# A change to a kernel

A Trainium2 kernel in Tile. Each change is traced through the code before it is run; then its result is given, and at the end why.

## The inputs

From the reference program:

~~~python
D_MODEL = 2048
BATCH = 1
SEQ = 512
DEPTH = 1
MIX_WIDTH = D_MODEL
CONV_WIDTH = MIX_WIDTH // 2
RWKV_WIDTH = MIX_WIDTH - CONV_WIDTH
HEAD_DIM = 64
N_RWKV_HEADS = RWKV_WIDTH // HEAD_DIM
N_CONV_GROUPS = CONV_WIDTH // HEAD_DIM
CONV_KERNEL = 31
DECAY_LORA = 96
ICLR_LORA = 96
GATE_LORA = 256
D_FF = ((8 * D_MODEL + 767) // 768) * 256
RMS_EPS = 1e-6
CONV_GN_EPS = 1e-5
RWKV_GN_EPS = 64e-5
N_MOD = 6
CONV_COLS = 2 * CONV_WIDTH
RWKV_COLS = 3 * RWKV_WIDTH + DECAY_LORA + ICLR_LORA + GATE_LORA
IN_COLS = CONV_COLS + RWKV_COLS
kernel_name = "hymba_style_conv_rwkv7_adaln_block"
_first_inputs = setup_inputs
_narrow_inputs = setup_inputs
~~~

The reference program's inputs, by name, type and shape:

~~~text
x: float32 [1, 512, 2048]
c: float32 [1, 2048]
w_ada: float32 [1, 2048, 12288]
b_ada: float32 [1, 12288]
norm1_g: float32 [1, 2048]
w_in: float32 [1, 2048, 5568]
tshift_mu: float32 [1, 3520]
conv_w: float32 [1, 31, 1024]
conv_b: float32 [1, 1024]
conv_gn_g: float32 [1, 1024]
conv_gn_b: float32 [1, 1024]
w0: float32 [1, 1024]
w_w2: float32 [1, 96, 1024]
a0: float32 [1, 1024]
a_w2: float32 [1, 96, 1024]
g_w2: float32 [1, 256, 1024]
k_k: float32 [1, 1024]
k_a: float32 [1, 1024]
r_k: float32 [1, 16, 64]
lnx_g: float32 [1, 1024]
lnx_b: float32 [1, 1024]
w_out: float32 [1, 2048, 2048]
norm2_g: float32 [1, 2048]
w_ff1: float32 [1, 2048, 5632]
w_ff3: float32 [1, 2048, 5632]
w_ff2: float32 [1, 5632, 2048]
norm_f_g: float32 [2048]
~~~

## The kernel

This version passes the check below. Parts that the changes do not touch are left out, as marked.

~~~python
import math
from contextlib import ExitStack
import concourse.bass as bass
import concourse.tile as tile
from concourse import mybir
from concourse._compat import with_exitstack
F32 = mybir.dt.float32
F32R = mybir.dt.float32r
AF = mybir.ActivationFunctionType
ALU = mybir.AluOpType
AX = mybir.AxisListType
PSUM = bass.MemoryType.PSUM
DRAM = bass.MemoryType.DRAM
P = 128
T = 512
D = 2048
KB = D // P
NT = T // P
CW = 1024
NB = CW // P
C = 64
NC = T // C
DFF = 5632
NF = DFF // P
TAPS = 31
# ... lines 26 to 30 left out
class Block:
    def __init__(self, ctx, tc, ins, out):
        self.ctx, self.tc, self.nc = ctx, tc, tc.nc
        self.i = ins
        self.out = out
        e = ctx.enter_context
        self.const = e(tc.tile_pool(name="const", bufs=1))
        self.act = e(tc.tile_pool(name="act", bufs=1))
        self.ps = e(tc.tile_pool(name="ps", bufs=1, space=PSUM))
        self.dram = e(tc.tile_pool(name="spill", bufs=1, space=DRAM))
    def acc(self):
        return self.ps.tile([P, 512], F32, name="acc", bufs=3)
    def row_acc(self):
        if self.rowp is not None:
            return self.rowp.tile([P, 512], F32, name="row", bufs=5)
# ... lines 46 to 51 stand in the diff
    def g2(self):
        return self.bg.tile([P, 512], F32, name="g2", bufs=1)
    def mm(self, out, lhsT, rhs, start, stop):
        self.nc.tensor.matmul(out, lhsT=lhsT, rhs=rhs, start=start, stop=stop, skip_group_check=True)
    def mm3(self, out, wh, wl, xh, xl, start, stop):
        self.mm(out, wh, xh, start, False)
        self.mm(out, wh, xl, False, False)
        self.mm(out, wl, xh, False, stop)
    def split(self, hi, lo, x):
        self.nc.scalar.copy(out=hi, in_=x)
        self.nc.vector.tensor_tensor(out=lo, in0=x, in1=hi.bitcast(F32), op=ALU.subtract)
    def setup(self):
# ... lines 64 to 68 left out
        self.ident = cp.tile([P, P], F32, name="ident")
        g.memset(self.ident, 0.0)
        g.affine_select(out=self.ident, in_=self.ident, pattern=[[-1, P]], compare_op=ALU.not_equal,
                        fill=1.0, base=0, channel_multiplier=1)
        self.cols_head()
        self.bo = cp.tile([P, P], F32, name="bo")
# ... lines 75 to 82 left out
        for h in range(2):
            for q in range(2):
                g.affine_select(out=self.gm[h * 64:(h + 1) * 64, q], in_=self.gm[h * 64:(h + 1) * 64, q],
                                pattern=[[1, C]], compare_op=ALU.is_ge if q else ALU.is_gt,
                                fill=0.0, base=0, channel_multiplier=-1)
        self.bd = cp.tile([P, 4, 16], F32, name="bd")
        g.memset(self.bd, 1.0)
        for h in range(2):
            v = self.bd[h * 64:(h + 1) * 64]
            g.affine_select(out=v, in_=v, pattern=[[-16, 4], [0, 16]], compare_op=ALU.is_ge,
                            fill=0.0, base=0, channel_multiplier=1)
            g.affine_select(out=v, in_=v, pattern=[[16, 4], [0, 16]], compare_op=ALU.is_ge,
                            fill=0.0, base=15, channel_multiplier=-1)
        self.m16 = cp.tile([P, 4, 16], F32, name="m16")
        g.memset(self.m16, 0.0)
        g.tensor_copy(out=self.m16[:, 1], in_=self.bd[:, 0])
        g.tensor_copy(out=self.m16[:, 3], in_=self.bd[:, 2])
        self.rmask = cp.tile([P, NC, C], F32, name="rmask")
        g.memset(self.rmask, 1.0)
        g.memset(self.rmask[:, :, 0:1], 0.0)
# ... lines 103 to 109 stand in the diff
        rows = tmp.enter_context(self.tc.tile_pool(name="rows", bufs=1)).tile([P, P], F32, name="rows")
        nc.gpsimd.memset(rows, 0.0)
        at, where = 0, {}
        for dst, ap in parts:
            n, w = ap.shape
            nc.sync.dma_start(out=rows[at:at + n, 0:w], in_=ap)
            where[dst] = (at, n)
            at += n
        pt = self.aux()
        nc.tensor.transpose(out=pt[:, 0:P], in_=rows, identity=self.ident)
        cols = self.const.tile([P, P], F32, name=name)
        nc.vector.tensor_copy(out=cols, in_=pt[:, 0:P])
        tmp.close()
        return {k: cols[:, a:a + n] for k, (a, n) in where.items()}
    def cols_head(self):
        i = self.i
        r = lambda ap: ap.rearrange("a (n p) -> (a n) p", p=P)
        self.col = {}
        self.col.update(self.columns("colA", [
            ("c", r(i["c"])), ("b_ada", r(i["b_ada"])), ("norm1_g", r(i["norm1_g"]))]))
        sc = self.const.tile([P, KB], F32, name="sc")
        self.fn(sc, self.col["c"], AF.Silu)
        self.sc = sc
    def cols_rest(self):
        i, nc = self.i, self.nc
        r = lambda ap: ap.rearrange("a (n p) -> (a n) p", p=P)
        mu = i["tshift_mu"]
        lo = 3 * CW
        parts = [("mu", r(mu[:, 0:lo])), ("mu_w", mu[:, lo:lo + 96]), ("mu_a", mu[:, lo + 96:lo + 192]),
                 ("mu_g", r(mu[:, lo + 192:lo + 448]))]
        for n in ("norm2_g", "conv_b", "conv_gn_g", "conv_gn_b", "w0", "a0", "k_k", "k_a", "lnx_g", "lnx_b"):
            parts.append((n, r(i[n])))
        parts.append(("r_k", i["r_k"].rearrange("a (n two) p -> (a n) (two p)", two=2)))
        self.col.update(self.columns("colB", parts))
        cw = i["conv_w"].rearrange("a t (n p) -> (a t n) p", p=P)
        half = 16 * NB
        a = self.columns("colC", [("w", cw[0:half])])["w"]
        b = self.columns("colD", [("w", cw[half:])])["w"]
        self.tap = lambda t, n: (a if t < 16 else b)[:, (t % 16) * NB + n:(t % 16) * NB + n + 1]
        nmu = 28
        at = self.col["mu"]
        om = self.const.tile([P, 28], F32, name="om")
        for k, s, n in (("mu", 0, 24), ("mu_w", 24, 1), ("mu_a", 25, 1), ("mu_g", 26, 2)):
            nc.vector.tensor_scalar(out=om[:, s:s + n], in0=self.col[k], scalar1=-1.0, scalar2=1.0,
                                    op0=ALU.mult, op1=ALU.add)
            self.col["om" + k[2:]] = om[:, s:s + n]
        oka = self.const.tile([P, NB], F32, name="oka")
        nc.vector.tensor_scalar(out=oka, in0=self.col["k_a"], scalar1=-1.0, scalar2=1.0,
                                op0=ALU.mult, op1=ALU.add)
        self.col["ok_a"] = oka
    SETS = {AF.Exp: "exp_and_others", AF.Ln: "natural_log",
            AF.Sigmoid: "sigmoid_and_others", AF.Tanh: "sigmoid_and_others",
            AF.Silu: "silu_and_others", AF.Sqrt: "sqrt_and_others"}
    def fn(self, out, in_, func, **kw):
        name = self.SETS[func]
        nc, tc = self.nc, self.tc
        with ExitStack() as st:
            if self.last_fn is not None:
                st.enter_context(tc.issue_after(self.last_fn))
            if name != self.table:
                self.last_fn = nc.scalar.preload_act_table_set(name).ins
# ... lines 171 to 177 stand in the diff
                                   in_=w[:, col:col + P].rearrange("(k p) c -> p k c", p=P))
        def step(j, hi, lo):
            if j == 0:
                u["acc"] = self.acc()
# ... lines 182 to 213 stand in the diff
            self.split(h, l, p[1][:, q * 512:(q + 1) * 512])
            p[2].append(h)
            p[3].append(l)
        for _ in range(2):
            fetch()
# ... lines 219 to 232 stand in the diff
        self.nc.vector.scalar_tensor_tensor(out=out[:, 1:T], in0=ps[0:n, 0:T - 1], scalar=mu[0:n],
                                            in1=out[:, 1:T], op0=ALU.mult, op1=ALU.add)
    def xh_tile(self):
        return self.act.tile([P, T], F32R, name="xh", bufs=KB)
    def xl_tile(self):
        return self.act.tile([P, T], F32R, name="xl", bufs=KB)
    def rstd_tokens(self, ss, out):
        nc = self.nc
        self.fn(out, ss, AF.Sqrt, scale=1.0 / D, bias=self.bias[:, 5:6])
        nc.vector.reciprocal(out=out, in_=out)
        t = self.const.tile(list(out.shape), F32, name="newton", bufs=2)
        nc.vector.tensor_scalar(out=t, in0=ss, scalar1=-0.5 / D, scalar2=-0.5e-6, op0=ALU.mult, op1=ALU.add)
        nc.vector.tensor_tensor(out=t, in0=t, in1=out, op=ALU.mult)
        nc.vector.tensor_tensor(out=t, in0=t, in1=out, op=ALU.mult)
        nc.vector.scalar_tensor_tensor(out=out, in0=t, scalar=1.5, in1=out, op0=ALU.add, op1=ALU.mult)
    def rstd_rows(self, pool, x, junk):
        nc = self.nc
        ss = pool.tile([P, 4], F32, name="ss", bufs=4)
        for j in range(2):
            nc.scalar.activation(out=junk[j], in_=x[:, j * 1024:(j + 1) * 1024], func=AF.Square,
                                 accum_out=ss[:, j:j + 1])
        nc.vector.tensor_tensor(out=ss[:, 2:3], in0=ss[:, 0:1], in1=ss[:, 1:2], op=ALU.add)
        self.rstd_tokens(ss[:, 2:3], ss[:, 3:4])
        return ss[:, 3:4]
    def head(self):
# ... lines 258 to 260 left out
        G = 2
        W = G * P
        NW = LORA + 3 * P
        starts = [0, 96, 192, 320, LORA, LORA + P, LORA + 2 * P]
        with self.tc.tile_pool(name="head", bufs=1) as hp:
            big = lambda: hp.tile([P, D], F32, name="wa", bufs=7)
            load = {}
            def loads(g):
                for part in (1, 0):
                    for half in range(2):
                        wa = big()
# ... lines 272 to 276 left out
            def loads_in(g):
                wi = hp.tile([P, G, NW], F32, name="wi", bufs=2)
                rows = i["w_in"][0, g * W:(g + 1) * W, :].rearrange("(k p) c -> p k c", p=P)
# ... lines 280 to 290 left out
            sq = hp.tile([P, NT], F32, name="sq")
            rs = hp.tile([P, NT], F32, name="rs")
# ... lines 293 to 300 left out
            xn = []
            for k in range(KB):
                pt = self.acc()
                for t in range(NT):
                    nc.tensor.transpose(out=pt[:, t * P:(t + 1) * P], in_=xs[t][:, k * P:(k + 1) * P],
                                        identity=self.ident)
                xk = hp.tile([P, T], F32, name="xn", bufs=KB)
# ... lines 308 to 314 left out
            accs = [self.acc() for _ in range(3)] + [self.bg.tile([P, 512], F32, name=n, bufs=1)
# ... lines 316 to 333 left out
            def make_h(g, sh, md):
                col = self.gg()
# ... lines 336 to 339 left out
                ks = slice(g * G, (g + 1) * G)
                v.tensor_tensor(out=s1[:, 0:G], in0=col[:, 0:G], in1=b_ada[:, ks], op=ALU.add)
                v.tensor_tensor(out=s1[:, G:], in0=col[:, G:2 * G], in1=bsc[:, ks], op=ALU.add)
                v.tensor_tensor(out=s1[:, G:], in0=s1[:, G:], in1=self.col["norm1_g"][:, ks], op=ALU.mult)
                for j in range(G):
                    k = g * G + j
                    v.tensor_scalar(out=xn[k], in0=xn[k], scalar1=s1[:, G + j:G + j + 1], scalar2=s1[:, j:j + 1],
                                    op0=ALU.mult, op1=ALU.add)
                    h, l = self.xh_tile(), self.xl_tile()
                    self.split(h, l, xn[k])
                    self.xh.append(h)
                    self.xl.append(l)
            def weights(g):
                out = []
                for j in range(G):
                    wh = hp.tile([P, NW], F32R, name="wih", bufs=2)
                    wl = hp.tile([P, NW], F32R, name="wil", bufs=2)
                    self.split(wh, wl, load[g][:, j])
                    out.append((wh, wl))
                return out
            def main(g, ws):
                for j in range(G):
                    k = g * G + j
                    wh, wl = ws[j]
                    for a, s in zip(accs, starts):
# ... lines 365 to 370 stand in the diff
                    loads_in(g + 1)
                make_h(g, *m)
                ws = weights(g)
                if g + 1 < NG:
                    m = mods(g + 1)
                main(g, ws)
            self.lora(accs[:4])
        return accs[4:]
    def lora(self, ps):
        nc, c = self.nc, self.col
        cp = self.const
        self.th = cp.tile([P, T], F32, name="th")
        self.xa = cp.tile([P, T], F32, name="xa")
        self.sg = [cp.tile([P, T], F32, name=f"sg{j}") for j in range(2)]
        self.shift(self.th[0:96], ps[0], c["mu_w"], c["om_w"])
        self.fn(self.th[0:96], self.th[0:96], AF.Tanh)
        self.shift(self.xa[0:96], ps[1], c["mu_a"], c["om_a"])
        for j in range(2):
            self.shift(self.sg[j], ps[2 + j], c["mu_g"][:, j:j + 1], c["om_g"][:, j:j + 1])
            self.fn(self.sg[j], self.sg[j], AF.Sigmoid)
    def rwkv_in(self, b, name, ps):
        c, k = self.col, "rkv".index(name)
        t = self.rp.tile([P, T], F32, name=name, bufs=2 if name == "v" else 1)
# ... lines 394 to 400 stand in the diff
        r, k, vv = (self.rkv[n] for n in "rkv")
        one = lambda n: c[n][:, b:b + 1]
        cs = slice(b * P, (b + 1) * P)
        ch = lambda t: t.rearrange("p (n c) -> p n c", c=C)
        A, B = slice(0, 64), slice(64, 128)
        l1 = rp.tile([P, 2, P], F32, name="l1")
        nc.sync.dma_start(out=l1[0:96, 0], in_=i["w_w2"][0, :, cs])
        nc.sync.dma_start(out=l1[0:96, 1], in_=i["a_w2"][0, :, cs])
        l2 = rp.tile([P, 2, P], F32, name="l2", bufs=2)
        nc.sync.dma_start(out=l2, in_=i["g_w2"][0, :, cs].rearrange("(k p) c -> p k c", p=P))
        yield
        za = self.aux()
        self.mm(za, l1[0:96, 1], self.xa[0:96], True, True)
        a = rp.tile([P, T], F32, name="a")
        self.fn(a, za, AF.Sigmoid, bias=one("a0"))
# ... lines 416 to 431 stand in the diff
        self.fn(pe_[:, :, 1:C + 1], ch(L), AF.Exp, scale=-DECAY)
# ... lines 433 to 440 stand in the diff
        kn = rp.tile([P, T], F32, name="kn")
        v.scalar_tensor_tensor(out=kn, in0=k, scalar=one("k_k"), in1=rn, op0=ALU.mult, op1=ALU.mult)
        ar = rp.tile([P, NC, 2, C], F32, name="ar", bufs=2)
        bk = rp.tile([P, NC, 3, C], F32, name="bk")
        v.scalar_tensor_tensor(out=ar[:, :, 0], in0=ch(kn), scalar=-1.0, in1=pe_[:, :, 0:C],
                               op0=ALU.mult, op1=ALU.mult)
        yield
        v.tensor_tensor(out=kn, in0=kn, in1=a, op=ALU.mult)
        v.tensor_tensor(out=bk[:, :, 0], in0=ch(kn), in1=ch(pi), op=ALU.mult)
        s.copy(out=bk[64:P, :, 2], in_=bk[64:P, :, 0])
        yield
        mp = ch(self.gg())
        for n in range(NC):
            self.mm(mp[A, n], bk[A, n, 0], ar[A, n, 0], True, True)
            self.mm(mp[B, n], bk[B, n, 0], ar[B, n, 0], True, True)
            if n == NC // 2 - 1:
                yield
        M = rp.tile([P, NC, C], F32, name="M")
        mask = lambda q: self.gm[:, q:q + 1].broadcast_to([P, NC, C])
        v.tensor_tensor(out=M, in0=mp, in1=mask(0), op=ALU.mult)
        X = {}
# ... lines 462 to 477 left out
        for _ in inv:
            yield
        self.scans.append((b, vv, ar, bk, pe_, bv, l2, X["x"]))
    def inverse(self, M, res):
        nc, rp = self.nc, self.rp
# ... lines 483 to 495 left out
        lane = rp.tile([64, 16, 16], F32, name="lane")
# ... lines 497 to 503 left out
        tmp = rp.tile([64, 16, 16], F32, name="tmp16")
# ... lines 505 to 514 left out
        xt = rp.tile([64, 16, 16], F32, name="tmp16")
        s.copy(out=xt, in_=x.rearrange("l c i -> l i c"))
        out = []
        for src, nm, nb in ((x, "D16", 2), (xt, "T16", 1)):
            d = rp.tile([P, NC, 16], F32, name="dd", bufs=2)
            d1 = self.dram.tile([NC, P, 16], F32, name=nm + "d", bufs=2)
# ... lines 521 to 543 left out
        s.copy(out=w1, in_=wp)
# ... lines 545 to 553 left out
        for n in range(NC):
            for h in (0, 64):
                lo, hi = slice(h, h + 32), slice(h + 32, h + 64)
                self.mm(p[hi, n, 0:32], M[lo, n, 32:64], t16[lo, n, 0:32], True, True)
        for h in (0, 64):
            hi = slice(h + 32, h + 64)
            (s.copy if h else v.tensor_copy)(out=w2[hi], in_=p[hi, :, 0:32])
        yield
        for n in range(NC):
            for h in (0, 64):
                lo, hi = slice(h, h + 32), slice(h + 32, h + 64)
                self.mm(p[lo, n, 32:64], w2[hi, n], d16[hi, n, 32:64], True, True)
        for h in (0, 64):
            lo = slice(h, h + 32)
            (s.copy if h else v.tensor_copy)(out=d16[lo, :, 32:64], in_=p[lo, :, 32:64])
        res["x"] = d16
        yield
    def rwkv_scan(self, b, vv, ar, bk, pe_, bv, l2, X):
        nc, c, rp = self.nc, self.col, self.rp
        s, v, pe = nc.scalar, nc.vector, nc.tensor
        one = lambda n: c[n][:, b:b + 1]
        ch = lambda t: t.rearrange("p (n c) -> p n c", c=C)
        f = lambda t: t.rearrange("p a c -> p (a c)")
        A, B = slice(0, 64), slice(64, 128)
        mask = lambda q: self.gm[:, q:q + 1].broadcast_to([P, NC, C])
        UV = rp.tile([P, NC, 2, C], F32, name="UV")
        vp = ch(self.g2())
        for n in range(NC):
            tk = slice(n * C, (n + 1) * C)
            self.mm(vp[B, n], vv[A, tk], self.cen[A, A], True, True)
            self.mm(vp[A, n], vv[B, tk], self.cen[B, B], True, True)
# ... lines 585 to 591 stand in the diff
            self.mm(npp[A, n], bk[B, n, 1], ar[B, n, 0], True, True)
        v.tensor_tensor(out=ch(N), in0=npp, in1=mask(0), op=ALU.mult)
        N = ch(N)
        yield
        bkT = rp.tile([P, 2, NC, C], F32, name="bkT")
        for h, (hs, k0) in enumerate(((A, 0), (B, 1))):
            tp = ch(self.g2())
            for n in range(NC):
                pe.transpose(out=tp[:, n], in_=f(bk[hs, n, k0:k0 + 2]), identity=self.ident[hs, hs])
            s.copy(out=bkT[:, h], in_=tp)
            yield
        Q = rp.tile([P, 2, NC, C], F32, name="Q")
        for h, (hs, top, bot) in enumerate(((A, 0, 1), (B, 1, 0))):
            qp = ch(self.g2())
            for n in range(NC):
                self.mm(qp[A, n], bk[hs, n, top], ar[hs, n, 1], True, True)
                self.mm(qp[B, n], bk[hs, n, bot], ar[hs, n, 1], True, True)
            v.tensor_tensor(out=Q[:, h], in0=qp, in1=mask(1), op=ALU.mult)
            yield
        nvp = ch(self.g2())
        for n in range(NC):
            self.mm(nvp[A, n], N[B, n], UV[B, n, 0], True, True)
            self.mm(nvp[B, n], N[A, n], UV[A, n, 1], True, True)
        NV = rp.tile([P, NC, C], F32, name="NV")
        s.copy(out=NV, in_=nvp)
# ... lines 617 to 619 left out
        for n in range(NC):
# ... lines 621 to 632 left out
            s.copy(out=UV[B, n, 1], in_=fp[B, C:2 * C])
            tk = slice(n * C, (n + 1) * C)
            if S is not None:
                self.mm(Y[A, tk], S[A], ar[A, n, 1], True, False)
                self.mm(Y[B, tk], S[B], ar[B, n, 1], True, False)
            yield
            if n < NC - 1:
                self.mm(fp[A, 2 * C:3 * C], bkT[:, 0, n], UV[:, n, 0], True, True)
                self.mm(fp[B, 2 * C:3 * C], bkT[:, 1, n], UV[:, n, 1], True, True)
                Sn = rp.tile([P, C], F32, name="S", bufs=2)
                pc = pe_[:, n, C:C + 1]
                if S is None:
                    v.tensor_scalar(out=Sn, in0=fp[:, 2 * C:3 * C], scalar1=pc, scalar2=None, op0=ALU.mult)
                else:
                    v.scalar_tensor_tensor(out=Sn, in0=fp[:, 2 * C:3 * C], scalar=pc, in1=Sp,
                                           op0=ALU.mult, op1=ALU.add)
            self.mm(Y[A, tk], UV[:, n, 0], Q[:, 0, n], S is None, True)
            self.mm(Y[B, tk], UV[:, n, 1], Q[:, 1, n], S is None, True)
            if n < NC - 1:
                S = Sn
                if n < NC - 2:
# ... lines 654 to 660 stand in the diff
        self.mm(var, self.bo, y2, True, True)
# ... lines 662 to 668 stand in the diff
        for j in range(2):
# ... lines 670 to 686 stand in the diff
        s, v = nc.scalar, nc.vector
        one = lambda n: c[n][:, b:b + 1]
        y = [rp.tile([P, T], F32, name=f"cy{j}") for j in range(2)]
        v.tensor_scalar(out=y[0], in0=u[:, 0:T], scalar1=self.tap(0, b), scalar2=one("conv_b"),
                        op0=ALU.mult, op1=ALU.add)
        v.tensor_scalar(out=y[1], in0=u[:, 1:1 + T], scalar1=self.tap(1, b), scalar2=None, op0=ALU.mult)
        for t in range(2, TAPS):
            v.scalar_tensor_tensor(out=y[t % 2], in0=u[:, t:t + T], scalar=self.tap(t, b), in1=y[t % 2],
                                   op0=ALU.mult, op1=ALU.add)
            if t % 2:
                yield
        v.tensor_tensor(out=y[0], in0=y[0], in1=y[1], op=ALU.add)
        yield
        yc = self.aux()
        self.mm(yc, self.cen, y[0], True, True)
        yield
        s.copy(out=y[0], in_=yc)
        s.activation(out=y[1], in_=y[0], func=AF.Square)
        yield
        var = self.aux()
        self.mm(var, self.bo, y[1], True, True)
# ... lines 708 to 722 stand in the diff
            wa = self.w.tile([P, 512], F32, name="wa", bufs=3)
            nc.sync.dma_start(out=wa, in_=self.i["w_ada"][0, r * P:(r + 1) * P, c0:c0 + 512])
            return wa
        was = [load(0), load(1)]
        yield
        yield
        for r in range(KB):
            if r + 2 < KB:
                was.append(load(r + 2))
            nc.vector.scalar_tensor_tensor(out=acc, in0=was[r], scalar=self.sc[:, r:r + 1],
                                           in1=acc, op0=ALU.mult, op1=ALU.add)
            yield
# ... lines 735 to 899 stand in the diff
_INS = ["x", "c", "w_ada", "b_ada", "norm1_g", "w_in", "tshift_mu", "conv_w", "conv_b", "conv_gn_g",
        "conv_gn_b", "w0", "w_w2", "a0", "a_w2", "g_w2", "k_k", "k_a", "r_k", "lnx_g", "lnx_b", "w_out",
        "norm2_g", "w_ff1", "w_ff3", "w_ff2", "norm_f_g"]
def kernel(**inputs):
    import numpy as _np
    import concourse.bacc as _bacc
    import concourse.tile as _tile
    from concourse import mybir as _mybir
    from concourse.bass_utils import run_bass_kernel_spmd as _run
    nc = _bacc.Bacc("TRN2", target_bir_lowering=False, num_devices=1)
    arrays, args = {}, {}
    for name in _INS:
        a = _np.ascontiguousarray(inputs[name])
        arrays[f"in_{name}_dram"] = a
        args[name] = nc.dram_tensor(f"in_{name}_dram", a.shape, _mybir.dt.from_np(a.dtype), kind="ExternalInput").ap()
    out = nc.dram_tensor("out_0_dram", (1, T, D), F32, kind="ExternalOutput").ap()
# ... lines 916 to 919 left out
~~~

## The check

Each version is built for the chip and then run in the instruction-level simulator with its race detector on. The run must end, and the outputs must be finite and agree with the reference within bounds. A version can fail by a data race, a semaphore race, a deadlock, NaN or inf, wrong values, a read of memory that it has not written, or a refusal by the build. The simulator fills memory that was never written with NaN and refuses most reads of bytes that still belong to an earlier tile. Tile gives a tile its slot at its first write; tiles of one tag take their slots in the order in which the code first writes them, while other ready work may be reordered; a deadlock over slots is found when the kernel is built. The race detector takes semaphore waits and drains, with what follows from them, as order. Queue order serves between TensorE's matmuls and transposes, except in the row-tile case below; on another engine it does not order a compute instruction's write after an earlier compute instruction's read, whatever the distance. It also counts as data races, when nothing orders them, two engines on one PSUM bank and 32-partition quadrant, reads included; two matmuls from different row tiles of one tiling mode into one bank and quadrant; and two Pool instructions in which different Q7 cores both read or both write the same 16 partitions, the cores being counted from each operand's start partition. A wait on an engine's compute instruction covers its earlier compute instructions. Most reads of SBUF or PSUM bytes last written under another tensor's name are refused, padding included.

## Change 1, to the kernel above

~~~diff
--- before.py
+++ after.py
@@ -46,6 +46,8 @@
         self.nrow += 1
         return self.gg() if self.nrow % 4 == 0 else self.acc()
     def aux(self):
+        if self.rowp is not None:
+            return self.row_acc()
         return self.bg.tile([P, 512], F32, name="ee", bufs=1)
     def gg(self):
         return self.bg.tile([P, 512], F32, name="gg", bufs=1)
@@ -103,7 +105,6 @@
         self.bias = cp.tile([P, 8], F32, name="bias")
         for j, v in enumerate((1e-24 * LN_SCALE, -1e-24, 0.5 * math.log(LN_SCALE), 64e-5, 1e-5, 1e-6)):
             g.memset(self.bias[:, j:j + 1], v)
-        self.cols_rest()
     def columns(self, name, parts):
         nc = self.nc
         tmp = ExitStack()
@@ -171,7 +172,7 @@
                 self.table = name
             with tc.issue_after(self.last_fn):
                 self.last_fn = nc.scalar.activation(out=out, in_=in_, func=func, **kw).ins
-    def col_unit(self, w, col, xh, xl, done):
+    def col_unit(self, w, col, xh, xl, done, before=None, stepped=None):
         u = {}
         def load(ws):
             self.nc.sync.dma_start(out=ws.rearrange("p (k c) -> p k c", c=P),
@@ -182,32 +183,40 @@
             for k in (2 * j, 2 * j + 1):
                 a = slice((k % 4) * P, (k % 4 + 1) * P)
                 self.mm3(u["acc"], hi[k // 4][:, a], lo[k // 4][:, a], xh[k], xl[k], k == 0, k == KB - 1)
+            if stepped:
+                stepped(j)
             if j == 7:
                 done(u["acc"])
-        return load, step
-    def row_unit(self, w, k0, cc, xh, xl, accs, first, last, done=None):
+        return load, step, before
+    def row_unit(self, w, ks, cc, xh, xl, accs, first, last, done=None, before=None):
         def load(ws):
-            self.nc.sync.dma_start(out=ws.rearrange("p (k c) -> p k c", c=512),
-                                   in_=w[k0 * P:(k0 + 4) * P, cc * 512:(cc + 1) * 512].rearrange("(k p) c -> p k c", p=P))
+            v = ws.rearrange("p (k c) -> p k c", c=512)
+            j = 0
+            while j < 4:
+                n = 1
+                while j + n < 4 and ks[j + n] == ks[j] + n:
+                    n += 1
+                self.nc.sync.dma_start(out=v[:, j:j + n], in_=w[ks[j] * P:(ks[j] + n) * P, cc * 512:(cc + 1) * 512]
+                                       .rearrange("(k p) c -> p k c", p=P))
+                j += n
         def step(j, hi, lo):
             if j == 0 and first:
                 accs.extend(self.row_acc() for _ in range(NT))
             k = j // 2
             for t in (2 * (j % 2), 2 * (j % 2) + 1):
                 ts = slice(t * P, (t + 1) * P)
-                self.mm3(accs[t], xh[k][:, ts], xl[k][:, ts], hi[k], lo[k], first and k == 0, last and k == 3)
+                self.mm3(accs[t], xh[ks[k]][:, ts], xl[ks[k]][:, ts], hi[k], lo[k], first and k == 0, last and k == 3)
                 if last and k == 3 and done:
                     done(t, accs[t])
-        return load, step
-    def stream(self, units, lanes):
+        return load, step, before
+    def stream(self, units):
         pend = []
         def fetch():
             u = next(units, None)
-            if u is None:
-                return
-            ws = self.w.tile([P, D], F32, name="ws", bufs=2)
-            u[0](ws)
-            pend.append([u[1], ws, [], []])
+            if u is not None:
+                ws = self.w.tile([P, D], F32, name="ws", bufs=2)
+                u[0](ws)
+                pend.append((u, ws, [], []))
         def split(p, q):
             h = self.w.tile([P, 512], F32R, name="wh", bufs=5)
             l = self.w.tile([P, 512], F32R, name="wl", bufs=5)
@@ -219,14 +228,15 @@
         for q in range(4):
             split(pend[0], q)
         while pend:
-            cur = pend.pop(0)
+            u, _, hi, lo = pend.pop(0)
             fetch()
+            if u[2]:
+                u[2]()
             for j in range(8):
-                cur[0](j, cur[2], cur[3])
+                u[1](j, hi, lo)
                 if pend and j % 2 == 1:
                     split(pend[0], j // 2)
-                for l in lanes:
-                    next(l, None)
+                yield
     def shift(self, out, ps, mu, om):
         n = out.shape[0]
         self.nc.scalar.activation(out=out, in_=ps[0:n], func=AF.Identity, scale=om[0:n])
@@ -365,6 +375,7 @@
                         self.mm3(a, wh[:, s:s + P], wl[:, s:s + P], self.xh[k], self.xl[k], k == 0, k == KB - 1)
             NG = KB // G
             m = mods(0)
+            self.cols_rest()
             for g in range(NG):
                 if g + 1 < NG:
                     loads(g + 1)
@@ -394,7 +405,7 @@
         self.shift(t, ps, c["mu"][:, 8 * k + b:8 * k + b + 1], c["om"][:, 8 * k + b:8 * k + b + 1])
         self.rkv[name] = t
     def tmp(self):
-        return self.rp.tile([P, T], F32, name="e", bufs=3)
+        return self.rp.tile([P, T], F32, name="e", bufs=2)
     def rwkv_pre(self, b):
         nc, c, i, rp = self.nc, self.col, self.i, self.rp
         s, v, pe, g = nc.scalar, nc.vector, nc.tensor, nc.gpsimd
@@ -416,16 +427,18 @@
         sq = self.tmp()
         s.activation(out=sq, in_=k, func=AF.Square, scale=one("k_k"))
         yield
+        ssq = self.aux()
+        self.mm(ssq, self.bo, sq, True, True)
+        rn = self.tmp()
+        s.activation(out=rn, in_=ssq, func=AF.Relu, bias=self.bias[:, 1:2])
+        yield
         zw = self.aux()
         self.mm(zw, l1[0:96, 0], self.th[0:96], True, True)
-        dl = self.tmp()
-        self.fn(dl, zw, AF.Sigmoid, bias=one("w0"))
-        yield
         L = self.tmp()
-        v.tensor_tensor_scan(out=L, data0=self.rmask.rearrange("p n c -> p (n c)"), data1=dl, initial=0.0,
+        self.fn(L, zw, AF.Sigmoid, bias=one("w0"))
+        yield
+        v.tensor_tensor_scan(out=L, data0=self.rmask.rearrange("p n c -> p (n c)"), data1=L, initial=0.0,
                              op0=ALU.mult, op1=ALU.add)
-        ssq = self.aux()
-        self.mm(ssq, self.bo, sq, True, True)
         yield
         pe_ = rp.tile([P, NC, C + 1], F32, name="pe_", bufs=2)
         g.memset(pe_[:, :, 0:1], 1.0)
@@ -433,8 +446,6 @@
         pi = rp.tile([P, T], F32, name="pi")
         self.fn(pi, L, AF.Exp, scale=DECAY)
         yield
-        rn = self.tmp()
-        s.activation(out=rn, in_=ssq, func=AF.Relu, bias=self.bias[:, 1:2])
         self.fn(rn, rn, AF.Ln, scale=LN_SCALE, bias=self.bias[:, 0:1])
         self.fn(rn, rn, AF.Exp, scale=-0.5, bias=self.bias[:, 2:3])
         yield
@@ -585,7 +596,7 @@
         s.copy(out=UV[B, :, 0], in_=vp[B])
         s.copy(out=UV[A, :, 1], in_=vp[A])
         yield
-        N = self.tmp()
+        N = rp.tile([P, T], F32, name="f")
         npp = ch(self.g2())
         for n in range(NC):
             self.mm(npp[B, n], bk[A, n, 1], ar[A, n, 0], True, True)
@@ -654,7 +665,7 @@
                     Sp = rp.tile([P, C], F32, name="Sp", bufs=2)
                     s.activation(out=Sp, in_=S, func=AF.Identity, scale=pe_[:, n + 1, C:C + 1])
             yield
-        y2 = self.tmp()
+        y2 = rp.tile([P, T], F32, name="f")
         s.activation(out=y2, in_=Y, func=AF.Square)
         yield
         var = self.aux()
@@ -662,7 +673,7 @@
         self.fn(y2, var, AF.Ln, scale=1.0 / 64, bias=self.bias[:, 3:4])
         self.fn(y2, y2, AF.Exp, scale=-0.5)
         yield
-        o = self.tmp()
+        o = y2
         v.scalar_tensor_tensor(out=o, in0=Y, scalar=one("lnx_g"), in1=y2, op0=ALU.mult, op1=ALU.mult)
         v.scalar_tensor_tensor(out=o, in0=o, scalar=one("lnx_b"), in1=bv, op0=ALU.add, op1=ALU.add)
         gp = self.aux()
@@ -670,17 +681,16 @@
             self.mm(gp, l2[:, j], self.sg[j], j == 0, j == 1)
         yield
         v.tensor_tensor(out=o, in0=o, in1=gp, op=ALU.mult)
-        nc.sync.dma_start(out=self.mix[NB + b], in_=o)
+        self.mix_out(NB + b, o)
         yield
     def conv_val(self, b, ps):
         self.cval = ps
     def conv_gate(self, b, ps):
         nc, rp = self.nc, self.rp
-        sg = self.tmp()
-        self.fn(sg, ps, AF.Sigmoid)
         u = rp.tile([P, TAPS - 1 + T], F32, name="cu")
         nc.gpsimd.memset(u[:, 0:TAPS - 1], 0.0)
-        nc.vector.tensor_tensor(out=u[:, TAPS - 1:], in0=self.cval, in1=sg, op=ALU.mult)
+        self.fn(u[:, TAPS - 1:], ps, AF.Sigmoid)
+        nc.vector.tensor_tensor(out=u[:, TAPS - 1:], in0=self.cval, in1=u[:, TAPS - 1:], op=ALU.mult)
         self.convs.append((b, u))
     def conv(self, b, u):
         nc, c, rp = self.nc, self.col, self.rp
@@ -708,15 +718,15 @@
         self.fn(y[1], var, AF.Ln, scale=1.0 / 64, bias=self.bias[:, 4:5])
         self.fn(y[1], y[1], AF.Exp, scale=-0.5)
         yield
-        o = self.tmp()
+        o = y[0]
         v.scalar_tensor_tensor(out=o, in0=y[0], scalar=one("conv_gn_g"), in1=y[1], op0=ALU.mult, op1=ALU.mult)
         self.fn(o, o, AF.Silu, bias=one("conv_gn_b"))
-        nc.sync.dma_start(out=self.mix[b], in_=o)
-        yield
-    def ada(self, part, cc, pool):
+        self.mix_out(b, o)
+        yield
+    def ada(self, part, cc):
         nc = self.nc
         c0 = part * D + cc * 512
-        acc = pool.tile([P, 512], F32, name="ada")
+        acc = self.w.tile([P, 512], F32, name="ada")
         nc.gpsimd.memset(acc, 0.0)
         nc.sync.dma_start(out=acc[0:1], in_=self.i["b_ada"][0:1, c0:c0 + 512])
         def load(r):
@@ -735,165 +745,194 @@
         yield
         yield
         self.acc_ada = acc
-    def ada_rows(self, part, cc, out, pool, psum):
-        yield from self.ada(part, cc, pool)
+    def ada_rows(self, part, cc, out, psum):
+        yield from self.ada(part, cc)
         p = psum()
         self.mm(p, self.ones, self.acc_ada, True, True)
         self.nc.scalar.copy(out=out[:, cc * 512:(cc + 1) * 512], in_=p)
-    def ada_cols(self, part, cc, out, pool, psum):
-        yield from self.ada(part, cc, pool)
+    def ada_cols(self, part, cc, out, psum):
+        yield from self.ada(part, cc)
         p = psum()
         for j in range(4):
             self.mm(p[:, j:j + 1], self.acc_ada[:, j * P:(j + 1) * P], self.ones[:, 0:1], True, True)
         self.nc.vector.tensor_copy(out=out[:, cc * 4:(cc + 1) * 4], in_=p[:, 0:4])
-    def lane(self, queue, fn):
-        while True:
-            if queue:
-                yield from fn(*queue.pop(0))
-            else:
-                yield
-    def add_row(self, x1, rows, cc, pool):
+    def add_row(self, cc):
         a = slice(cc * 512, (cc + 1) * 512)
         v = self.nc.vector
         def done(t, acc):
-            tm = pool.tile([P, 512], F32, name="tm", bufs=3)
-            v.tensor_tensor(out=tm, in0=acc, in1=rows[:, a], op=ALU.mult)
-            v.tensor_tensor(out=x1[t][:, a], in0=x1[t][:, a], in1=tm, op=ALU.add)
+            tm = self.ff.tile([P, 512], F32, name="tm", bufs=3)
+            v.tensor_tensor(out=tm, in0=acc, in1=self.rows[:, a], op=ALU.mult)
+            v.tensor_tensor(out=self.x1[t][:, a], in0=self.x1[t][:, a], in1=tm, op=ALU.add)
         return done
+    def mix_out(self, k, o):
+        if self.w_in_done:
+            self.mix_split(k, o)
+        else:
+            self.nc.sync.dma_start(out=self.mix[k], in_=o)
+            self.spilled.append(k)
+    def mix_split(self, k, o):
+        self.mh[k], self.ml[k] = self.xh_tile(), self.xl_tile()
+        self.split(self.mh[k], self.ml[k], o)
+    def mix_back(self, n):
+        for _ in range(n):
+            if self.spilled:
+                k = self.spilled.pop(0)
+                o = self.w.tile([P, T], F32, name="wa", bufs=3)
+                self.nc.sync.dma_start(out=o, in_=self.mix[k])
+                self.mix_split(k, o)
     def run(self):
         nc, i, tc = self.nc, self.i, self.tc
         self.nrow, self.rowp = 0, None
         self.mix = self.dram.tile([KB, P, T], F32, name="mix")
-        bgs = ExitStack()
+        self.w_in_done, self.spilled, self.mh, self.ml = False, [], {}, {}
+        bgs, rps, ffs = ExitStack(), ExitStack(), self.ctx
         self.bg = bgs.enter_context(tc.tile_pool(name="bg", bufs=1, space=PSUM))
         self.setup()
         s2 = self.const.tile([P, KB], F32, name="s2")
         sh2 = self.const.tile([P, KB], F32, name="sh2")
         first = self.head()
         self.w = self.ctx.enter_context(tc.tile_pool(name="w", bufs=1))
-        with tc.tile_pool(name="rp", bufs=1) as rp:
-            self.rp = rp
-            self.rkv = {}
-            self.pres, self.scans, self.convs = [], [], []
-            for n, ps in zip("rkv", first):
-                self.rwkv_in(0, n, ps)
-            self.pres.append((0,))
-            w_in = i["w_in"][0]
-            def unit(kind, b):
+        self.rp = rps.enter_context(tc.tile_pool(name="rp", bufs=1))
+        self.rkv = {}
+        self.scans, self.convs = [], []
+        pres = []
+        adas = [(3 + b // 4, b % 4, (sh2, s2)[b // 4], self.aux) for b in range(8)]
+        for n, ps in zip("rkv", first):
+            self.rwkv_in(0, n, ps)
+        pres.append((0,))
+        lanes = [Lane(self.scans, self.rwkv_scan), Lane(pres, self.rwkv_pre), Lane(self.convs, self.conv),
+                 Lane(adas, self.ada_cols)]
+        def in_units():
+            last = ORDER[-1]
+            for kind, b in ORDER:
                 base = {"r": RWKV0, "k": RWKV0 + CW, "v": RWKV0 + 2 * CW, "val": 0, "gate": CW}[kind] + b * P
-                def done(ps):
+                def done(ps, kind=kind, b=b):
                     if kind in "rkv":
                         self.rwkv_in(b, kind, ps)
                         if kind == "r":
-                            self.pres.append((b,))
+                            pres.append((b,))
                     elif kind == "val":
                         self.conv_val(b, ps)
                     else:
                         self.conv_gate(b, ps)
-                return self.col_unit(w_in, base, self.xh, self.xl, done)
-            adas = [(3 + b // 4, b % 4, (sh2, s2)[b // 4], rp, self.aux) for b in range(8)]
-            order = []
-            for b in range(1, NB):
-                if b > 1:
-                    order += [("val", b - 2), ("gate", b - 2)]
-                order += [("k", b), ("v", b), ("r", b)]
-            order += [("val", 6), ("gate", 6), ("val", 7), ("gate", 7)]
-            lanes = [self.lane(q, fn) for q, fn in ((self.scans, lambda *a: self.rwkv_scan(*a)),
-                                                    (self.pres, self.rwkv_pre), (self.convs, self.conv),
-                                                    (adas, self.ada_cols))]
-            self.stream((unit(*o) for o in order), lanes)
-            while any((self.scans, self.pres, self.convs, adas)):
+                stepped = None
+                if (kind, b) == last:
+                    def stepped(j):
+                        self.w_in_done = True
+                        self.mix_back(2)
+                yield self.col_unit(i["w_in"][0], base, self.xh, self.xl, done, None, stepped)
+        ff = {}
+        def open_ff():
+            while any(l.busy for l in lanes):
                 for l in lanes:
                     next(l)
-            for _ in range(60):
-                for l in lanes:
-                    next(l)
-        nc.vector.scalar_tensor_tensor(out=s2, in0=s2, scalar=1.0, in1=self.col["norm2_g"], op0=ALU.add, op1=ALU.mult)
-        ff = self.ctx.enter_context(tc.tile_pool(name="ff", bufs=1))
-        x1 = []
-        for t in range(NT):
-            xt = ff.tile([P, D], F32, name="x1", bufs=NT)
-            nc.sync.dma_start(out=xt, in_=i["x"][0, t * P:(t + 1) * P, :])
-            x1.append(xt)
-        rows = ff.tile([P, D], F32, name="rows", bufs=1)
-        mh, ml = {}, {}
-        for k in range(KB):
-            m = ff.tile([P, T], F32, name="tm", bufs=3)
-            nc.sync.dma_start(out=m, in_=self.mix[k])
-            mh[k], ml[k] = self.xh_tile(), self.xl_tile()
-            self.split(mh[k], ml[k], m)
+            lanes.clear()
+            self.mix_back(KB)
+            rps.close()
+            self.ff = ffs.enter_context(tc.tile_pool(name="ff", bufs=1))
+            self.x1 = []
+            for t in range(NT):
+                xt = self.ff.tile([P, D], F32, name="x1", bufs=NT)
+                nc.sync.dma_start(out=xt, in_=i["x"][0, t * P:(t + 1) * P, :])
+                self.x1.append(xt)
+            self.rows = self.ff.tile([P, D], F32, name="rows", bufs=1)
+            nc.vector.scalar_tensor_tensor(out=s2, in0=s2, scalar=1.0, in1=self.col["norm2_g"],
+                                           op0=ALU.add, op1=ALU.mult)
+            lanes.append(Lane([(2, cc, self.rows, self.aux) for cc in range(4)], self.ada_rows))
+        def open_rows():
+            bgs.close()
+            self.rowp = self.ctx.enter_context(tc.tile_pool(name="rowp", bufs=1, space=PSUM))
         def out_units():
             for cc in range(4):
                 accs = []
-                for n, k4 in enumerate(range(0, KB, 4)):
-                    yield self.row_unit(i["w_out"][0], k4, cc, [mh[k] for k in range(k4, k4 + 4)],
-                                        [ml[k] for k in range(k4, k4 + 4)], accs, n == 0, n == 3,
-                                        self.add_row(x1, rows, cc, ff))
-        def g1():
-            for cc in range(4):
-                yield from self.ada_rows(2, cc, rows, ff, self.aux)
-        g1 = g1()
-        self.stream(out_units(), [g1])
-        xn = []
-        for t in range(NT):
-            xt = [ff.tile([P, D // 2], F32, name="hid", bufs=8) for _ in range(2)]
-            rs = self.rstd_rows(ff, x1[t], xt)
-            for j in range(2):
-                nc.vector.tensor_scalar(out=xt[j], in0=x1[t][:, j * 1024:(j + 1) * 1024], scalar1=rs,
-                                        scalar2=None, op0=ALU.mult)
-            xn.append(xt)
-        xh, xl = [], []
-        for k in range(KB):
-            pt = self.acc()
+                for n, ks in enumerate(OUT_ORDER):
+                    before = {(0, 3): open_ff, (1, 0): open_rows}.get((cc, n))
+                    yield self.row_unit(i["w_out"][0], ks, cc, self.mh, self.ml, accs, n == 0, n == 3,
+                                        self.add_row(cc), before)
+        h2, l2 = [], []
+        def make_h2():
+            for l in lanes:
+                while l.busy:
+                    next(l)
+            lanes.clear()
+            ff = self.ff
+            xn = []
             for t in range(NT):
-                nc.tensor.transpose(out=pt[:, t * P:(t + 1) * P], in_=xn[t][k // 8][:, (k % 8) * P:(k % 8 + 1) * P],
-                                    identity=self.ident)
-            h, l = self.xh_tile(), self.xl_tile()
-            tm = ff.tile([P, T], F32, name="tm", bufs=3)
-            nc.vector.tensor_scalar(out=tm, in0=pt, scalar1=s2[:, k:k + 1], scalar2=sh2[:, k:k + 1],
-                                    op0=ALU.mult, op1=ALU.add)
-            self.split(h, l, tm)
-            xh.append(h)
-            xl.append(l)
-        def g2():
-            for cc in range(4):
-                yield from self.ada_rows(5, cc, rows, ff, self.aux)
+                xt = [ff.tile([P, D // 2], F32, name="hid", bufs=8) for _ in range(2)]
+                rs = self.rstd_rows(ff, self.x1[t], xt)
+                for j in range(2):
+                    nc.vector.tensor_scalar(out=xt[j], in0=self.x1[t][:, j * 1024:(j + 1) * 1024], scalar1=rs,
+                                            scalar2=None, op0=ALU.mult)
+                xn.append(xt)
+            for k in range(KB):
+                pt = self.row_acc()
+                for t in range(NT):
+                    nc.tensor.transpose(out=pt[:, t * P:(t + 1) * P],
+                                        in_=xn[t][k // 8][:, (k % 8) * P:(k % 8 + 1) * P], identity=self.ident)
+                h, l = self.xh_tile(), self.xl_tile()
+                tm = ff.tile([P, T], F32, name="tm", bufs=3)
+                nc.vector.tensor_scalar(out=tm, in0=pt, scalar1=s2[:, k:k + 1], scalar2=sh2[:, k:k + 1],
+                                        op0=ALU.mult, op1=ALU.add)
+                self.split(h, l, tm)
+                h2.append(h)
+                l2.append(l)
+            lanes.append(Lane([(5, cc, self.rows, self.row_acc) for cc in range(4)], self.ada_rows))
         def ff_units():
             f0 = 0
+            hh, hl = {}, {}
             while f0 < NF:
                 n = min(8, NF - f0)
-                hh, hl = [], []
                 for f in range(f0, f0 + n):
                     def d1(ps):
-                        self.sl = ff.tile([P, T], F32, name="tm", bufs=3)
+                        self.sl = self.ff.tile([P, T], F32, name="tm", bufs=3)
                         self.fn(self.sl, ps, AF.Silu)
-                    def d3(ps):
+                    def d3(ps, f=f):
                         nc.vector.tensor_tensor(out=self.sl, in0=self.sl, in1=ps, op=ALU.mult)
-                        hd = ff.tile([P, 2, T], F32R, name="hid", bufs=8)
+                        hd = self.ff.tile([P, 2, T], F32R, name="hid", bufs=8)
                         self.split(hd[:, 0], hd[:, 1], self.sl)
-                        hh.append(hd[:, 0])
-                        hl.append(hd[:, 1])
-                    yield self.col_unit(i["w_ff1"][0], f * P, xh, xl, d1)
-                    yield self.col_unit(i["w_ff3"][0], f * P, xh, xl, d3)
+                        hh[f], hl[f] = hd[:, 0], hd[:, 1]
+                    yield self.col_unit(i["w_ff1"][0], f * P, h2, l2, d1, None if f else make_h2)
+                    yield self.col_unit(i["w_ff3"][0], f * P, h2, l2, d3)
                 for cc in range(4):
                     accs = []
-                    for k4 in range(0, n, 4):
-                        yield self.row_unit(i["w_ff2"][0], f0 + k4, cc, LateList(hh, k4), LateList(hl, k4), accs,
-                                            k4 == 0, k4 + 4 == n, self.add_row(x1, rows, cc, ff))
+                    for k4 in range(f0, f0 + n, 4):
+                        yield self.row_unit(i["w_ff2"][0], list(range(k4, k4 + 4)), cc, hh, hl, accs,
+                                            k4 == f0, k4 + 4 == f0 + n, self.add_row(cc))
                 f0 += n
-        self.stream(ff_units(), [g2()])
+        def units():
+            yield from in_units()
+            yield from out_units()
+            yield from ff_units()
+        for _ in self.stream(units()):
+            for l in lanes:
+                next(l)
+        ff, x1, rows = self.ff, self.x1, self.rows
         nc.sync.dma_start(out=rows, in_=i["norm_f_g"].rearrange("(o d) -> o d", o=1).broadcast_to([P, D]))
         for t in range(NT):
             jk = [ff.tile([P, D // 2], F32, name="hid", bufs=8) for _ in range(2)]
             rs = self.rstd_rows(ff, x1[t], jk)
             nc.vector.scalar_tensor_tensor(out=x1[t], in0=x1[t], scalar=rs, in1=rows, op0=ALU.mult, op1=ALU.mult)
             nc.sync.dma_start(out=self.out[0, t * P:(t + 1) * P, :], in_=x1[t])
-        bgs.close()
-class LateList:
-    def __init__(self, items, start):
-        self.items, self.start = items, start
-    def __getitem__(self, k):
-        return self.items[self.start + k]
+ORDER = [("k", 1), ("v", 1), ("r", 1)]
+for _b in range(2, NB):
+    ORDER += ([("val", _b - 3), ("gate", _b - 3)] if _b > 2 else []) + [("k", _b), ("v", _b), ("r", _b)]
+for _b in (5, 6, 7):
+    ORDER += [("val", _b), ("gate", _b)]
+OUT_ORDER = [[8, 9, 10, 11], [12, 13, 14, 0], [1, 2, 3, 4], [5, 6, 15, 7]]
+class Lane:
+    def __init__(self, queue, fn):
+        self.queue, self.fn, self.job = queue, fn, None
+    @property
+    def busy(self):
+        return bool(self.job or self.queue)
+    def __next__(self):
+        if self.job is None and self.queue:
+            self.job = self.fn(*self.queue.pop(0))
+        if self.job is not None:
+            try:
+                next(self.job)
+            except StopIteration:
+                self.job = None
 @with_exitstack
 def block_kernel(ctx: ExitStack, tc: tile.TileContext, ins: dict, out: bass.AP):
     Block(ctx, tc, ins, out).run()
~~~

### Trace

1. The diff in order.
- `aux` returns `row_acc()` once `rowp` is set (PSUM tags `ee`, `row`).
- `cols_rest()` moves from `setup` to the head, after `mods(0)` (pool `rows`, tag `ee`).
- `col_unit`/`row_unit` return `(load, step, before)`. `row_unit` takes a list `ks`, loading runs of rows by separate DMAs. `stream` becomes a generator that calls `u[2]()` before a unit's steps.
- `tmp` goes from 3 to 2 buffers. `rwkv_pre` reorders `ssq`, `rn`, `L`. `rwkv_scan` uses a new tag `f`.
- `conv_gate` puts its sigmoid straight into `cu`. `conv` reuses `y[0]`.
- `ada` takes its tile from pool `w`.
- `mix_out`, `mix_split`, `mix_back` place late mixer blocks directly in `xh`/`xl` slots.
- `run` chains input, output and feed-forward units in one stream. `open_ff` and `open_rows` change pools between units, and `Lane` replaces the closure lanes.

2. `cols_rest` in the head. Its `aux()` writes and reads one `ee` tile per `columns` call, before `main(0)` writes any accumulator. Even if an entry of `accs` carries the name `ee`, slots go at first write, and the four transposes come first. The `rows` pool adds 512 bytes and closes inside the call. The names used by `mods(0)` and `make_h` come from `colA`, filled in `setup`. Closed.

3. `row_unit` loads. For `ks = [12, 13, 14, 0]`, `j=0` gives `n=3`: a DMA of rows 1536 to 1919 into `v[:, 0:3]`. Then `j=3`, `n=1` takes rows 0 to 127 into `v[:, 3:4]`. For `[5, 6, 15, 7]` the runs are 2, 1, 1. All four blocks of `ws` are written, and `xh[ks[k]]` matches `hi[k]`.

4. `tmp` with two buffers. In `rwkv_pre`, `sq` takes slot 0 and `rn` slot 1. `L` takes slot 0 once `self.mm(ssq, self.bo, sq, True, True)` has read `sq`. `rn` lives to `kn` and `L` to `pi`, so two slots carry the printed part. The scan over `L` in place reads and writes the same index. In `rwkv_scan`, `N` is last read by `nvp`, before `y2` takes tag `f`. Closed for the printed lines; any `tmp` in lines 462 to 477 is left out.

5. Can the in-place sigmoid in `conv_gate` close a cycle, since `fn` chains every activation through `issue_after`? `cu` has one slot by default, so gate b waits for conv b-1's taps. Those need `cy0`/`cy1` back from conv b-2, whose `fn` calls must come earlier in the chain. Gates 5, 6 and 7 finish at steps 263, 279 and 295, counted from 0. `conv` makes 19 yields: 14 in the taps, then 5. Conv 5 runs from step 263 and its Silu is traced at 281; gate 7's sigmoid comes at 295. Conv 6's taps therefore depend on nothing behind gate 7 in the chain. Closed.

6. `gg` in the output phase. With `rowp` None, the four accumulators of `cc=0` are three `acc` and one `gg`. The `gg` one is held from step 297 until unit (0,3) ends. A `gg` use in `rwkv_pre(7)` after step 297 would wait on an accumulator that itself needs `mh[15]`, a cycle. The pre job's length depends on yields in left-out lines of `inverse`, so this stays undecided. The 296 input steps for eight pre jobs allow about 36 each.

7. `mix_back` in the last input unit. `stepped(j)` comes after the matmuls on k = 2j and 2j+1, and two tiles per step reuse slots those matmuls release. The `wa` tiles it reads into are filled by DMA first. All sixteen mixer blocks fit in 16 slots. Closed.

8. Pools. `rps.close()` follows the draining of all lanes, and `rp` is the top SBUF pool. `bgs.close()` comes before unit (1,0), when the `done` calls of `cc=0` have been traced. `rowp` has 5 banks and `acc` 3, together 8. Moving `ada` to `w` leaves the sum of `w` and `ff` unchanged.

9. Who writes `self.rows` before the first read? The tile is created in `open_ff`, which runs at `{(0, 3): open_ff, ...}`, just before the eight steps of unit cc=0, n=3. Its only writer in this phase is the lane added there: `lanes.append(Lane([(2, cc, self.rows, self.aux) for cc in range(4)], self.ada_rows))`. `open_ff` does not advance that lane; it only drains the old ones.

10. Reader. Unit (0,3) has `last` true. At j=6, k = 3, so `if last and k == 3 and done: done(t, accs[t])` fires for t = 0 and 1, then at j=7 for t = 2 and 3. `done` runs `v.tensor_tensor(out=tm, in0=acc, in1=self.rows[:, a], op=ALU.mult)` with `a = slice(0, 512)`.

11. Writer, counted. `ada` yields twice after the first loads, once for each r in 0..15, and twice more before `self.acc_ada = acc`: 20 yields. `self.nc.scalar.copy(out=out[:, cc * 512:(cc + 1) * 512], in_=p)` is reached on the 21st `next`. The lane gets one `next` per step, after that step's body. By j=6 of unit (0,3) it has had 6, and by j=7 it has had 7. So the multiply on `rows[:, 0:512]` is traced at least 14 calls before the first write of those bytes.

12. Could dependency tracking put the copy first? Dependencies come from the traced access history. The read has no earlier write to depend on, and the later copy becomes a write after that read. Before the change, the `g1` lane started with the first output unit. It had 30 calls by the first `done`, past the 21 needed, so the gate row existed. Draining the input lanes late and creating `rows` only at unit (0,3) removed that lead.

13. The second column chunk. The copy for `cc=1` comes on call 42. The read in unit (1,3) at j=6 comes after 8 + 24 + 6 = 38 calls, so it is early too. For `cc=2` the read comes after 70 calls against a copy on call 63, which is in time. The fault therefore covers chunks 0 and 1.

14. `make_h2` drains the lane before the feed-forward part, so `rows` is complete only then. The lane for part 5 starts with the first feed-forward unit, whose first `done` into `x1` comes more than 100 steps later. Those reads are fine.

15. Weighing. The `gg` cycle of step 6 is possible but depends on unseen yields. The read of `rows[:, 0:512]` before any write is fixed by printed counts, 6 calls against 21, and no schedule repairs it. Those bytes lie in a fresh `ff` tile over space that `rp` has just given up, so they are unwritten or still another tile's. The forecast is a refused read of unwritten memory at the first gated residual multiply. NaN in the output or a stall over the tile's missing slot are less likely ways for the same fault to show.

Verdict before the run: it reads memory that it has not written, or goes out of bounds (chance of passing: 4 in 100).

### Result

The version read memory that it had not written, or went out of bounds.

~~~text
RuntimeError: Attempt to read data for sbuf tensor rows_9007 (id: 1206) accessed memory that's potentially conflicting with
  - xn_288 (line 317, id: 45)
  - ar_7549 (line 454, id: 1008)
  - bk_7550 (line 455, id: 1009)
~~~

## Trying a fix

Steps 9 to 13 found it: `rows_9007` is `self.rows`, read after 6 of 21 needed calls. Its new slot overlays bytes of `xn_288`, `ar_7549` and `bk_7550`, unwritten as `rows`. The repair supplies 21 calls in `open_ff`, which also puts chunk 1 in time.

~~~diff
--- before.py
+++ after.py
@@ -840,4 +840,6 @@
                                            op0=ALU.add, op1=ALU.mult)
             lanes.append(Lane([(2, cc, self.rows, self.aux) for cc in range(4)], self.ada_rows))
+            for _ in range(21):
+                next(lanes[0])
         def open_rows():
             bgs.close()
~~~

Chunk 0 is copied on call 21, inside `open_ff`, before any `done` reads it. Chunk 1 needs 42 calls and has 21 + 38 = 59; chunks 2 and 3 gain the same lead. The extra calls use only `ada`, `wa` and the drained `ee`, so no space is added and the held accumulators are not needed. The risk is a second fault after the first gated residual, hidden by the refused read, in `make_h2` or the row accumulators. Chance of passing: 84 in 100.

The patched version gave wrong values.

~~~text
output 0 (1, 512, 2048): relative error 1.147e+00 (under 2e-2 is asked for); farthest at (0, 17, 1203): 195.09429931640625 for -173.1251678466797
~~~

### A second try, on top of the first

The refused read is gone; wrong values that it hid now show. `rwkv_pre` fetches `self.rkv` only when its job starts, not when it is queued. `ORDER` now puts `("k", 2)` straight after `("r", 1)`: `r` 1 queues job 1 at step 23, and `k` 2 replaces `self.rkv["k"]` at step 31. Before the change that came at step 47. `Lane` also spends one more call on a job's end. If job 0 has at least 30 yields, job 1 starts after step 30 and takes block 2's `k` with block 1's weights. The yields of `inverse` are left out, so this is the likely cause. Each job must carry its own tiles, whatever the lag. A copy of `self.rkv` in both `pres` entries supplies that and keeps the new order.

~~~diff
--- before.py
+++ after.py
@@ -407,8 +407,8 @@
     def tmp(self):
         return self.rp.tile([P, T], F32, name="e", bufs=2)
-    def rwkv_pre(self, b):
+    def rwkv_pre(self, b, rkv):
         nc, c, i, rp = self.nc, self.col, self.i, self.rp
         s, v, pe, g = nc.scalar, nc.vector, nc.tensor, nc.gpsimd
-        r, k, vv = (self.rkv[n] for n in "rkv")
+        r, k, vv = (rkv[n] for n in "rkv")
         one = lambda n: c[n][:, b:b + 1]
         cs = slice(b * P, (b + 1) * P)
@@ -800,5 +800,5 @@
         for n, ps in zip("rkv", first):
             self.rwkv_in(0, n, ps)
-        pres.append((0,))
+        pres.append((0, dict(self.rkv)))
         lanes = [Lane(self.scans, self.rwkv_scan), Lane(pres, self.rwkv_pre), Lane(self.convs, self.conv),
                  Lane(adas, self.ada_cols)]
@@ -811,5 +811,5 @@
                         self.rwkv_in(b, kind, ps)
                         if kind == "r":
-                            pres.append((b,))
+                            pres.append((b, dict(self.rkv)))
                     elif kind == "val":
                         self.conv_val(b, ps)
~~~

Every job reads the `r`, `k` and `v` of its own block, even when it starts after the next block's projection. The lane counts do not move and no space is added. The new risk is a slot wait: `k` has one buffer, so `k` 2 holds its `acc` tile until job 1 has read `k` 1. Gate 0's sigmoid, at step 63, probably comes after those reads in the `fn` chain. A longer lag, or another source of the wrong values, would fail. Chance of passing: 77 in 100.

The patched version passed the check.

The pass confirms both patches together: the first removed the refused read, the second the wrong values that remained. The patched version was not run on a chip. It cures both faults and keeps the change's order of units. The second cause guessed at left-out yields; the pass bears out the late fetch but counts no yields. Given up are 21 lane calls spread over steps, now made in a block in `open_ff`. The later chunks still rest on counts, so a guard in `done` is another place to mend.

## Why change 1 failed

The check's own text gives the rule for the first fault: most reads of SBUF or PSUM bytes last written under another tile's name are refused. Tile orders accesses as traced, so the multiply had no writer before it. Until the change, lane `g1` started with the first output unit and kept the copy ahead.

The second fault has a rule of its own: a generator's body runs at its first `next`, so what it fetches from a shared dict is what stands there then, not what stood there when the job was queued. Before the change, `("val", 0)` and `("gate", 0)` stood between `("r", 1)` and `("k", 2)` and gave job 1 another 16 steps to start. Tile could not help, as it orders accesses to the tile that the code names, and the code named the wrong one.

Both faults would matter on a chip too: the first multiplies the residual's update by stale bytes, and the second gives a job another block's tile. Not run.

The trace in hindsight. Steps 9 to 11 decided the first failure. Step 13's 42 against 38 and 63 against 70 recount correctly, so chunk 1 was a second early read. Step 15 foresaw that the bytes would be in space `rp` gave up.

The trace missed the second fault. Step 6 counted the calls that eight pre jobs may take, but no step asked when a job reads `self.rkv` against when the next block's `k` replaces it. An average over the input phase also hides the tightest place, which is block 1, where no `val` and `gate` stand before `k` 2.

One slip: step 14 says that `rows` is complete only when `make_h2` drains the lane. Without the patch the copy for cc=3 already comes on call 84, before its read after 8 + 64 + 24 + 6 = 102 calls and before the 104 calls of the output phase end.

Step 6 rested on left-out yields. A slot deadlock is found at build, and the patched version passed with the same calls to the pre jobs, so no such cycle exists there. Steps 4 and 5 leaned on printed lines only.

To carry over. When a change moves a tile's creation and its generator-driven writer later in a shared stream, count the writer's `next` calls up to its first write against the calls made before the first traced read, for each chunk. When it reorders the units that feed queued generators, check that each job's inputs are fixed at queueing, or are not replaced before the job fetches them, here at its first `next`.
